# A change to a kernel

A Trainium2 kernel in raw Bass. Each change is traced through the code before it is run; then its result is given, and at the end why.

## The inputs

From the reference program:

~~~python
D_MODEL = 1024
BATCH = 1
SEQ = 256
DEPTH = 1
MLSTM_HEADS = 4
MLSTM_WIDTH = D_MODEL
MLSTM_HEAD_DIM = MLSTM_WIDTH // MLSTM_HEADS
MLSTM_CHUNK = 64
CONV_WIDTH = 4
ATTN_PATTERNS = ((128, 1), (512, 4), (2048, 16))
ATTN_GROUP_HEADS = 4
ATTN_HEAD_DIM = 128
ATTN_HEADS = ATTN_GROUP_HEADS * len(ATTN_PATTERNS)
ATTN_WIDTH = ATTN_HEADS * ATTN_HEAD_DIM
ATTN_OUT_WIDTH = ATTN_GROUP_HEADS * ATTN_HEAD_DIM
ATTN_BLOCK = 128
ALIBI_MAX_BIAS = 8.0
N_EXPERTS = 16
N_EXPERT_GROUPS = 4
EXPERTS_PER_GROUP = N_EXPERTS // N_EXPERT_GROUPS
TOP_K = 2
D_FF_EXPERT = 512
IN_SPLITS = (MLSTM_WIDTH, MLSTM_WIDTH, MLSTM_WIDTH, MLSTM_WIDTH, 2 * MLSTM_HEADS,
             ATTN_WIDTH, ATTN_WIDTH, ATTN_WIDTH, D_MODEL, D_MODEL)
IN_COLS = sum(IN_SPLITS)
EPS = 1e-6
kernel_name = "hybrid_mlstm_dilated_alibi_moe_block"
_drawn_inputs = setup_inputs
def setup_inputs(seed: int = 0) -> dict:
    key = jax.random.key(seed)
    ks = jax.random.split(key, 24)
    nrm = lambda k, shape, s: jax.random.normal(k, shape, jnp.float32) * s
    D, H = D_MODEL, MLSTM_HEADS
    i_b = nrm(ks[5], (DEPTH, H), 0.1)
    f_b = jnp.linspace(3.0, 6.0, H, dtype=jnp.float32)[None, :] + nrm(ks[6], (DEPTH, H), 0.1)
    return {
        "x": nrm(ks[0], (BATCH, SEQ, D), 1.0),
        "c": nrm(ks[1], (BATCH, D), 1.0),
        "ada_w": nrm(ks[2], (DEPTH, D, 6 * D), 0.5 * D ** -0.5),
        "ada_b": nrm(ks[3], (DEPTH, 6 * D), 0.02),
        "w_in": nrm(ks[4], (DEPTH, D, IN_COLS), D ** -0.5),
        "mlstm_conv": nrm(ks[7], (DEPTH, CONV_WIDTH, 2 * MLSTM_WIDTH), CONV_WIDTH ** -0.5),
        "mlstm_gate_b": jnp.concatenate([i_b, f_b], axis=-1),
        "mlstm_norm_g": 1.0 + nrm(ks[8], (DEPTH, MLSTM_WIDTH), 0.02),
        "w_branch_m": nrm(ks[9], (DEPTH, MLSTM_WIDTH, D), MLSTM_WIDTH ** -0.5),
        "w_branch_a": nrm(ks[10], (DEPTH, ATTN_OUT_WIDTH, D), ATTN_OUT_WIDTH ** -0.5),
        "w_out": nrm(ks[11], (DEPTH, D, D), D ** -0.5),
        "router_w": nrm(ks[12], (D, N_EXPERTS), D ** -0.5),
        "router_b": nrm(ks[13], (N_EXPERTS,), 0.01),
        "w_gate_e": nrm(ks[14], (DEPTH, N_EXPERTS, D, D_FF_EXPERT), D ** -0.5),
        "w_up_e": nrm(ks[15], (DEPTH, N_EXPERTS, D, D_FF_EXPERT), D ** -0.5),
        "w_down_e": nrm(ks[16], (DEPTH, N_EXPERTS, D_FF_EXPERT, D), D_FF_EXPERT ** -0.5),
        "norm_mix_g": 1.0 + nrm(ks[17], (DEPTH, D), 0.02),
        "norm_ffn_g": 1.0 + nrm(ks[18], (DEPTH, D), 0.02),
        "final_norm_g": 1.0 + nrm(ks[19], (D,), 0.02),
    }
def setup_inputs(seed=0):
    import zlib
    import numpy as np
    out = dict(_drawn_inputs(seed))
    spreads = {}
    factors = {'mlstm_norm_g': 8.0, 'norm_mix_g': 5.663, 'norm_ffn_g': 2.811, 'final_norm_g': 2.838}
    for name, (base, spread) in spreads.items():
        noise = np.random.default_rng([zlib.crc32(name.encode()), seed]).standard_normal(out[name].shape)
        drawn = base * np.exp(spread * noise) if base else spread * noise
        out[name] = __import__('jax').numpy.asarray(drawn.astype(out[name].dtype))
    for name, factor in factors.items():
        out[name] = (out[name] * factor).astype(out[name].dtype)
    return out
~~~

## The kernel

This version passes the check below. Parts that the changes do not touch are left out, as marked.

~~~python
import math
from contextlib import ExitStack
import concourse.bass as bass
from concourse import mybir
ALU = mybir.AluOpType
ACT = mybir.ActivationFunctionType
F32 = mybir.dt.float32
F32R = mybir.dt.float32r
I32 = mybir.dt.int32
AX_X = mybir.AxisListType.X
P = 128
D = 1024
KT = D // P
T = 256
TT = T // P
NB = 512
KB = 4
EPS = 1e-6
NEG = -1e30
MH, MD = 4, 256
AH, AD, AG = 12, 128, 3
AM = AH // AG
PATTERNS = ((128, 1), (512, 4), (2048, 16))
NE, FF = 16, 512
GROUPS, PER = 4, 4
SLOTS = 64
VISITS = T // SLOTS
RAW, RING = 4, 3
IF_AT = 4 * D
IF_N = 2 * MH
IN_GROUPS = (
    [("qk", c, True) for c in range(0, 2 * D, NB)]
    + [("vm", c, False) for c in range(2 * D, 3 * D, NB)]
    + [("qa", c, True) for c in range(IF_AT + IF_N, IF_AT + IF_N + 1536, NB)]
    + [("ka", c, True) for c in range(IF_AT + IF_N + 1536, IF_AT + IF_N + 3072, NB)]
    + [("va", c, False) for c in range(IF_AT + IF_N + 3072, IF_AT + IF_N + 4608, NB)]
    + [("o", c, False) for c in range(3 * D, 4 * D, NB)]
    + [("gm", c, True) for c in range(IF_AT + IF_N + 4608, IF_AT + IF_N + 4608 + D, NB)]
    + [("ga", c, True) for c in range(IF_AT + IF_N + 4608 + D, IF_AT + IF_N + 4608 + 2 * D, NB)]
)
GROUP_LIST = IN_GROUPS + [("bm", 0, True), ("bm", NB, True), ("ba", 0, True), ("ba", NB, True),
                          ("wo", 0, False), ("wo", NB, False)]
EARLY = 3
BLOCKS = [(_g, _h * KB, _h == 0, _h == 1) for _h in range(2) for _g in range(EARLY)]
for _g, (_kind, _c, _cm) in list(enumerate(GROUP_LIST))[EARLY:]:
    _halves = 1 if _kind == "ba" else 2
    for _h in range(_halves):
        BLOCKS.append((_g, _h * KB, _h == 0, _h == _halves - 1))
LAST_BLOCK = {g: b for b, (g, _, _, end) in enumerate(BLOCKS) if end}
NBLK = len(BLOCKS)
BLK_IN = 2 * len(IN_GROUPS)
AHEAD = RING - 1
CONV_AT = {3: (0, 0), 4: (0, 1), 5: (1, 0), 6: (1, 1), 7: (2, 0), 8: (3, 0), 9: (3, 1), 10: (2, 1)}
GATES_AT, CUMSUM_AT, GATE_T_AT, GATE_BACK_AT = 9, 11, 12, 13
SCORE_M_AT = [14 + 2 * h for h in range(MH)]
VALUE_M_AT = [15 + 2 * h for h in range(MH)]
M_SCALE_AT = 22
MASKS_AT = 24
SCORE_A_AT = [28, 31, 34, 37]
TURN_A_AT = [30, 33, 36, 39]
VALUE_A_AT = [31, 34, 37, 40]
M_OUT_AT = 35
M_TURN_AT = [BLK_IN - 2, BLK_IN - 1]
FFN_COL_AT, SHIFT_LOGIT_AT = (42, 43), 44
BCAST_AT = {45: 0, 46: 3}
ADA_FIRST = 8
ADA_REST = 16
ADA_PE = (0,)
ADA_DVE = (1, 4, 5, 2, 3, 6, 7)
ADA_AT = {s: ADA_FIRST + i for i, s in enumerate([12, 13, 14, 15, 17, 18, 19, 21, 22, 23, 25, 26, 27, 30, 33, 36])}
STREAM = ([("ada", a) for a in (0, 1, 4, 5)] + [("w", 0), ("w", 1), ("ada", 2), ("ada", 3), ("w", 2)]
          + [("ada", 6), ("ada", 7), ("w", 3)])
for _s in range(2, NBLK):
    if _s + AHEAD < NBLK:
        STREAM.append(("w", _s + AHEAD))
    if _s in ADA_AT:
        STREAM.append(("ada", ADA_AT[_s]))
POS = {item: n for n, item in enumerate(STREAM)}
CHUNKS = 8
PAIR_CHUNKS = (("gate", 0), ("up", 0), ("gate", 1), ("up", 1), ("down", 0), ("down", 1))
BODY = 8
def build(nc, A, out):
    with ExitStack() as ctx:
        base = (nc.sbuf_base + 63) // 64 * 64
        ctx.enter_context(nc.sbuf_tensor("arena", [P, (nc.sbuf_usable_end - base) // 4 - 32], F32))
        K = 1024
        def at(name, kib, shape, dt=F32):
            return nc.alloc_sbuf_tensor_at(name, shape, dt, offset=base + int(kib * K))
        small_at = [192 * K]
        def small(name, shape, dt=F32):
            n = 4
            for s in shape[1:]:
                n *= s
            t = nc.alloc_sbuf_tensor_at(name, shape, dt, offset=base + small_at[0])
            small_at[0] += (n + 31) // 32 * 32
            assert base + small_at[0] <= nc.sbuf_usable_end - 256, (name, small_at[0])
            return t
        def sem(name):
            return ctx.enter_context(nc.semaphore(name))
        raw = [at(f"raw{i}", 8 * i, [P, KB, NB]) for i in range(RAW)]
        hi = [at(f"hi{i}", 32 + 8 * i, [P, KB, NB], F32R) for i in range(RING)]
        lo = [at(f"lo{i}", 56 + 8 * i, [P, KB, NB], F32R) for i in range(RING)]
        u_hi = at("u_hi", 80, [P, KT, T], F32R)
        u_lo = at("u_lo", 88, [P, KT, T], F32R)
# ... lines 105 to 156 left out
        w_m = turned[:, 0, :]
        p_m = turned[:, 1, :]
        dist_i = turned[:, 2, 0:T].bitcast(I32)
        dist_m = turned[:, 0, 0:T].bitcast(I32)
        vec = small("vec", [P, 104])
        rows = turned[:, 1, 0:P]
        cs = small("cs", [P, KT])
        st = small("st", [P, 40])
        chan = small("chan", [P, 3, KT])
        w_if = small("w_if", [P, KT, IF_N])
        wif = small("wif", [P, KT, 2 * IF_N], F32R)
        gate_b = small("gate_b", [P, IF_N])
        gm = small("gm", [P, 12, TT, MH])
        neg_row = h_m[0:MH, 0, 0:T]
        run_row = small("run_row", [MH, T])
        am = small("am", [P, 8])
        rw = small("rw", [P, KT, NE])
        rb = small("rb", [P, NE])
        ffn_col = small("ffn_col", [P, 2, KT])
        logit_shift = small("logit_shift", [P, NE])
        w_pair = small("w_pair", [P, TT, 2])
        many = small("many", [P, 2])
        many_i = small("many_i", [P, 2], I32)
        ps = [ctx.enter_context(nc.psum_tensor(f"ps{i}", [P, 512], F32)) for i in range(8)]
        x_loaded, c_loaded, rows_loaded, small_loaded, bias_loaded = (sem(n) for n in (
            "x_loaded", "c_loaded", "rows_loaded", "small_loaded", "bias_loaded"))
        raw_loaded = [sem(f"raw_loaded{i}") for i in range(RAW)]
        ada_done, ada_turned = sem("ada_done"), sem("ada_turned")
        hi_ready, lo_ready, block_done = sem("hi_ready"), sem("lo_ready"), sem("block_done")
        evac_act, evac_dve = sem("evac_act"), sem("evac_dve")
        consts_ready, acc_zero = sem("consts_ready"), sem("acc_zero")
        pool_step, act_step, dve_step = sem("pool_step"), sem("act_step"), sem("dve_step")
        pe_side, act_side, dve_side = sem("pe_side"), sem("act_side"), sem("dve_side")
        qk_ready = sem("qk_ready")
        x_again, fin_loaded = sem("x_again"), sem("fin_loaded")
        ring_loaded = [sem(f"ring_loaded{i}") for i in range(CHUNKS)]
        onehot_ready, slots_turned, gathered, xe_ready, scat_ready = (sem(n) for n in (
            "onehot_ready", "slots_turned", "gathered", "xe_ready", "scat_ready"))
        gate_up_half = sem("gate_up_half")
        gate_up_done, sg_ready, he_ready, he_turned, he_t_ready, down_done, y_ready = (sem(n) for n in (
            "gate_up_done", "sg_ready", "he_ready", "he_turned", "he_t_ready", "down_done", "y_ready"))
        moe_done, out_ready, stored = (sem(n) for n in ("moe_done", "out_ready", "stored"))
        order = {"pe": [], "act": [], "dve": []}
        def plan():
            pe, act, dve = order["pe"], order["act"], order["dve"]
            pe += ["x_t", "vec_t", "mod_col0"]
            act += ["c_silu", "x_ss", "x_sqrt", "x_up", "u_hi0"]
            dve += ["x_var", "x_norm", "vec", "chan0", "u_f32_0", "u_lo0"]
            for s in range(NBLK):
                if s == 0:
                    dve += ["chan1", "u_f32_1"]
                if s == 1:
                    act += ["u_hi1", "wif_hi"]; dve += ["u_lo1", "wif_lo"]
                if s == EARLY - 1:
                    pe.append("mod_col1")
                if s in CONV_AT:
                    act.append(f"conv{s}")
                if s == GATES_AT:
                    pe.append("gates"); dve.append("gate_abs"); act += ["gate_exp", "gate_ln"]
# ... lines 216 to 270 left out
        made = {"pe": 0, "act": 0, "dve": 0}
        def after(eng, *events):
            for e in events:
                engine, count = where[e]
                eng.wait_ge(side_sem[engine], count)
        def event(ins, name):
            engine, count = where[name]
            made[engine] += 1
            assert made[engine] == count, (name, made[engine], count)
            ins.then_inc(side_sem[engine], 1)
        def stepper(eng, s):
            count = [0]
            def step(ins):
                count[0] += 1
                ins.then_inc(s, 1)
                eng.wait_ge(s, count[0])
            return step
        conv_order = [g for g, half in CONV_AT.values() if half == 1]
        def evac_engine(g):
            return "dve" if GROUP_LIST[g][0] in ("qk", "bm", "ba", "wo") else "act"
        def banks_of(g):
            n = g if g < EARLY else (g - EARLY) % 2
            return 2 * n, 2 * n + 1
        def evacuated(eng, g):
            e = evac_engine(g)
            groups = [x for x in range(len(GROUP_LIST)) if evac_engine(x) == e]
            if e == "dve":
                groups = conv_order + groups[len(conv_order):]
            eng.wait_ge(evac_dve if e == "dve" else evac_act, groups.index(g) + 1)
        def raw_here(eng, item):
            n = POS[item]
            eng.wait_ge(raw_loaded[n % RAW], 16 * (n // RAW + 1))
            return raw[n % RAW]
        def used_up(eng, item):
            kind, n = item
            if kind == "w":
                eng.wait_ge(lo_ready, n + 1)
            elif n in ADA_PE:
                eng.wait_ge(ada_turned, ADA_PE.index(n) + 1)
            else:
                eng.wait_ge(ada_done, ada_count(n))
        def ada_count(a):
            return ADA_DVE.index(a) + 1 if a < ADA_FIRST else a + 1 - len(ADA_PE)
        def block_source(item):
            kind, n = item
            if kind == "ada":
                c, h = n // 2, n % 2
                return A["ada_w"][0].rearrange("(p k) n -> p k n", k=KT)[:, KB * h:KB * (h + 1), c * NB:(c + 1) * NB]
            g, k0, _, _ = BLOCKS[n]
            name, c, _ = GROUP_LIST[g]
            w = {"bm": "w_branch_m", "ba": "w_branch_a", "wo": "w_out"}.get(name, "w_in")
            return A[w][0].rearrange("(k p) n -> p k n", p=P)[:, k0:k0 + KB, c:c + NB]
        def hm_bank(h, k):
            return ps[(0, 1, 4, 5)[2 * h + k // 2]][:, (k % 2) * T:(k % 2 + 1) * T]
        m_i, m_f, m_abs, m_lf, m_cum, m_ng, m_g, m_floor, m_den, m_ss, m_rec, m_tmp = range(12)
        block = ctx.enter_context(nc.Block())
        @block.sync
        def _(sp):
            sp.dma_start(cs[:], A["c"].rearrange("b (p k) -> (b p) k", k=KT)).then_inc(c_loaded, 16)
            sp.dma_start(x_in[:], A["x"][0].rearrange("(t p) n -> p t n", p=P)).then_inc(x_loaded, 16)
            for n, item in enumerate(STREAM):
                if n >= RAW:
                    used_up(sp, STREAM[n - RAW])
                sp.dma_start(raw[n % RAW][:], block_source(item)).then_inc(raw_loaded[n % RAW], 16)
                if item == ("w", EARLY + 1):
                    sp.wait_ge(acc_zero, 1)
                    sp.dma_start(mod[0:1, :, :], A["ada_b"][0:1, 2 * D:6 * D].rearrange("a (m n) -> a m n", m=4)
                                 ).then_inc(bias_loaded, 16)
                if item == ("w", BLK_IN + 4):
                    after(sp, "hm_t1")
                    sp.dma_start(x_res[:], A["x"][0].rearrange("(t p) n -> p t n", p=P)).then_inc(x_again, 16)
            matrices = {"gate": A["w_gate_e"][0], "up": A["w_up_e"][0], "down": A["w_down_e"][0]}
            per_pair = len(PAIR_CHUNKS)
            def load_half(c, h):
                matrix, m = PAIR_CHUNKS[c % per_pair]
                w = matrices[matrix][(2 * (c // per_pair) + m) % NE].rearrange("(k p) n -> p k n", p=P)
                k = w.shape[1] // 2
                dst = ring[c % CHUNKS][:].rearrange("p (k n) -> p k n", k=2 * k)
                sp.dma_start(dst[:, h * k:(h + 1) * k, :], w[:, h * k:(h + 1) * k, :]).then_inc(ring_loaded[c % CHUNKS], 16)
            def load_chunk(c):
                load_half(c, 0)
                load_half(c, 1)
            def refill(v, js):
                for j in js:
                    matrix, m = PAIR_CHUNKS[j % per_pair]
                    n = NE * v + (2 * (j // per_pair) + m + 1)
                    if matrix == "down":
                        sp.wait_ge(down_done, n)
                        load_chunk(CHUNKS + j)
                    elif matrix == "gate":
                        for h, used in enumerate((gate_up_half, gate_up_done)):
                            sp.wait_ge(used, n)
                            load_half(CHUNKS + j, h)
                            load_half(CHUNKS + j + 1, h)
            sp.wait_ge(block_done, BLK_IN + 4)
            load_chunk(0)
            load_chunk(1)
            after(sp, "y_lo1")
            load_chunk(2)
            for n in range(2):
                used_up(sp, STREAM[-1])
                load_chunk(3 + n)
            sp.wait_ge(block_done, NBLK)
            for c in range(5, CHUNKS):
                load_chunk(c)
            after(sp, "x1_1_t1")
            sp.dma_start(fin_g[:], A["final_norm_g"].rearrange("(a n) -> a n", a=1).broadcast_to([P, D])).then_inc(fin_loaded, 16)
            per_visit = 3 * NE
            refill(0, range(per_visit - CHUNKS))
            after(sp, "many")
            again = sp.value_load(many_i[0:1, 0:1], min_val=0, max_val=1)
            with sp.If(again == 1):
                refill(0, range(per_visit - CHUNKS, per_visit))
                with sp.Fori(1, VISITS - 1) as v:
                    refill(v, range(per_visit))
                refill(VISITS - 1, range(per_visit - CHUNKS))
            for t in range(TT):
                sp.wait_ge(out_ready, t + 1)
                sp.dma_start(out[0, t * P:(t + 1) * P, :], scratch[:, t, :]).then_inc(stored, 16)
            sp.wait_ge(stored, 16 * TT)
        @block.gpsimd
        def _(pool):
            step = stepper(pool, pool_step)
            step(nc.gpsimd.memset(ones[:], 1.0))
            step(nc.gpsimd.memset(neg_tri[:], 0.0))
            nc.gpsimd.affine_select(out=ident[:], in_=neg_tri[:], compare_op=ALU.not_equal, fill=1.0, base=0,
                                    pattern=[[-1, P]], channel_multiplier=1).then_inc(consts_ready, 1)
            nc.gpsimd.affine_select(out=tri_le[:], in_=ones[:], compare_op=ALU.is_ge, fill=0.0, base=0,
                                    pattern=[[1, P]], channel_multiplier=-1).then_inc(consts_ready, 1)
            pool.wait_ge(consts_ready, 2)
            nc.gpsimd.affine_select(out=neg_tri[:], in_=neg_tri[:], compare_op=ALU.is_ge, fill=NEG, base=0,
                                    pattern=[[1, P]], channel_multiplier=-1).then_inc(consts_ready, 1)
            nc.gpsimd.iota(dist_i, pattern=[[-1, T]], base=P, channel_multiplier=1).then_inc(consts_ready, 1)
            nc.gpsimd.memset(mod[:], 0.0).then_inc(acc_zero, 1)
            after(pool, "a_prob3")
            nc.gpsimd.iota(slot_id, pattern=[[1, SLOTS]], base=0, channel_multiplier=0,
                           allow_small_or_imprecise_dtypes=True).then_inc(consts_ready, 1)
            nc.gpsimd.affine_select(out=tri_lt, in_=ones[:], compare_op=ALU.is_ge, fill=0.0, base=-1,
                                    pattern=[[1, P]], channel_multiplier=-1).then_inc(consts_ready, 1)
        @block.scalar
        def _(act):
            A_ = nc.scalar.activation
            step = stepper(act, act_step)
            def split_hi(b):
                src = raw_here(act, ("w", b))
                if b >= RING:
                    act.wait_ge(block_done, b - RING + 1)
                nc.scalar.copy(hi[b % RING][:], src[:]).then_inc(hi_ready, 1)
            act.dma_start(rows[0:64, :], A["mlstm_conv"][0].rearrange("j (c p) -> (j c) p", p=P)).then_inc(rows_loaded, 16)
            act.dma_start(rows[64:72, :], A["norm_mix_g"][0].rearrange("(c p) -> c p", p=P)).then_inc(rows_loaded, 16)
            act.dma_start(rows[72:80, :], A["mlstm_norm_g"][0].rearrange("(c p) -> c p", p=P)).then_inc(rows_loaded, 16)
            act.dma_start(rows[80:96, :], A["ada_b"][0, 0:2 * D].rearrange("(c p) -> c p", p=P)).then_inc(rows_loaded, 16)
            act.dma_start(rows[96:104, :], A["norm_ffn_g"][0].rearrange("(c p) -> c p", p=P)).then_inc(rows_loaded, 16)
            act.wait_ge(c_loaded, 16)
            event(A_(cs[:], cs[:], ACT.Silu), "c_silu")
            act.wait_ge(x_loaded, 16)
            step(A_(h_m[:, 0, :], x_in[:, 0, :], ACT.Square, accum_out=st[:, 0:1]))
            event(A_(h_m[:, 0, :], x_in[:, 1, :], ACT.Square, accum_out=st[:, 1:2]), "x_ss")
            after(act, "x_var")
            event(A_(st[:, 4:6], st[:, 2:4], ACT.Sqrt), "x_sqrt")
            act.dma_start(w_if[:], A["w_in"][0].rearrange("(k p) n -> p k n", p=P)[:, :, IF_AT:IF_AT + IF_N]).then_inc(small_loaded, 16)
            act.dma_start(gate_b[:], A["mlstm_gate_b"][0:1, :].broadcast_to([P, IF_N])).then_inc(small_loaded, 16)
            act.dma_start(rw[:], A["router_w"].rearrange("(k p) n -> p k n", p=P)).then_inc(small_loaded, 16)
            act.dma_start(rb[:], A["router_b"].rearrange("(a n) -> a n", a=1).broadcast_to([P, NE])).then_inc(small_loaded, 16)
            after(act, "x_t")
            for n in range(4):
                ins = nc.scalar.copy(x_t[:, 2 * n:2 * n + 2, :], ps[4 + n][:].rearrange("p (c t) -> p c t", c=2))
            event(ins, "x_up")
            def u_split_hi(j):
                after(act, "x_up", f"chan{j}")
                for k in range(KB * j, KB * (j + 1)):
                    ins = A_(u_hi[:, k, :], x_t[:, k, :], ACT.Identity, scale=chan[:, 2, k:k + 1], bias=chan[:, 0, k:k + 1])
                event(ins, f"u_hi{j}")
            split_hi(0)
            u_split_hi(0)
            split_hi(1)
            for s in range(NBLK):
                if s + AHEAD < NBLK:
                    split_hi(s + AHEAD)
                if s == 1:
# ... lines 451 to 453 left out
                if s in CONV_AT:
# ... lines 455 to 459 left out
                    event(ins, f"conv{s}")
                if s - 1 in CONV_AT and CONV_AT[s - 1][1] == 1:
                    gq = CONV_AT[s - 1][0]
                    evacuated(act, gq)
                    A_(qk_m[:, 4 * gq:4 * gq + 4, :], qk_m[:, 4 * gq:4 * gq + 4, :], ACT.Silu).then_inc(qk_ready, 1)
                g, _, _, end = BLOCKS[s]
                kind, _, _ = GROUP_LIST[g]
                if end and evac_engine(g) == "act":
                    act.wait_ge(block_done, s + 1)
                    first = min(x for x, (n, _, _) in enumerate(GROUP_LIST) if n == kind)
                    j = g - first
                    banks = banks_of(g)
                    func = ACT.Sigmoid if kind in ("o", "gm", "ga") else ACT.Copy
                    if kind == "o" and j == 0:
                        after(act, "m_val3")
                    if kind == "gm" and j == 0:
                        after(act, "m_val3")
                    if kind == "qa" and j == 0:
                        after(act, "u_lo1")
                    dst = {"vm": v_m, "va": v_a, "o": sig_o, "qa": q_a, "ka": k_a, "gm": sig_gm, "ga": sig_ga}[kind]
                    for n, bank in enumerate(banks):
                        if kind in ("vm", "va", "o"):
                            view, src = dst[:, n, j * NB:(j + 1) * NB], ps[bank][:]
                        else:
                            view = dst[:, 4 * j + 2 * n:4 * j + 2 * n + 2, :]
                            src = ps[bank][:].rearrange("p (c t) -> p c t", c=2)
# ... lines 486 to 559 left out
            for t in range(TT):
                after(act, f"x1_1_t{t}", *(("x1_ss0",) if t == 0 else ("x1_ss1_t0",)))
                event(A_(squares[:], x_res[:, t, NB:D], ACT.Square, accum_out=st[:, 10 + t:11 + t]), f"x1_ss1_t{t}")
                after(act, f"x1_turn1_t{t}")
# ... lines 564 to 585 left out
                for s in range(2):
                    act.wait_ge(gate_up_done, n + (s + 1))
                    rows_s, rows_g = slice(64 * s, 64 * s + 64), slice(64 * (1 - s), 64 * (1 - s) + 64)
                    A_(sg[rows_s, :], ps[4 + s][rows_g, :], ACT.Silu).then_inc(sg_ready, 1)
                for s in range(2):
                    act.wait_ge(he_turned, n + (s + 1))
                    nc.scalar.copy(he_t[:, s], ps[6 - s][:, 0:FF // P * SLOTS].rearrange("p (k s) -> p k s", k=FF // P)
                                   ).then_inc(he_t_ready, 1)
            with act.Fori(0, NE // BODY) as i:
                for q in range(BODY // 2):
                    work_pair(i, q)
            after(act, "many")
            again = act.value_load(many_i[0:1, 0:1], min_val=0, max_val=1)
            with act.If(again == 1):
                with act.Fori(NE // BODY, VISITS * NE // BODY) as i:
                    for q in range(BODY // 2):
                        work_pair(i, q)
            A_(st[:, 31:32], st[:, 2:3], ACT.Sqrt)
            for t in range(TT):
                after(act, f"x2_t{t}")
                event(A_(x_hat[:, t, :], x_res[:, t, :], ACT.Square, accum_out=st[:, 16 + t:17 + t]), f"x2_ss{t}")
                after(act, f"x2_var{t}")
                event(A_(st[:, 20 + t:21 + t], st[:, 18 + t:19 + t], ACT.Sqrt), f"x2_sqrt{t}")
        @block.vector
        def _(dve):
            V = nc.vector
            step = stepper(dve, dve_step)
            ramp = rt[:, 15, 0, :]
            def split_lo(b):
                dve.wait_ge(hi_ready, b + 1)
                src = raw[POS[("w", b)] % RAW]
                V.tensor_tensor(lo[b % RING][:], src[:], hi[b % RING][:].bitcast(F32), ALU.subtract
                                ).then_inc(lo_ready, 1)
            def ada(a):
                src = raw_here(dve, ("ada", a))
                fresh = a < ADA_FIRST and (a % 2 == 0 or a - 1 in ADA_PE)
                if a % 2 and not fresh:
                    dve.wait_ge(ada_done, ada_count(a - 1))
                if a == ADA_FIRST:
                    dve.wait_ge(bias_loaded, 16)
                col = (a // 2) * NB
                dst = acc_a[:, col:col + NB] if a < ADA_FIRST else (
                    mod[:, (col - 2 * D) // D, (col % D):(col % D) + NB])
                for k in range(KB):
                    kk = KB * (a % 2) + k
                    if fresh and k == 0:
                        ins = V.tensor_scalar(dst, src[:, k, :], cs[:, kk:kk + 1], None, ALU.mult)
                    else:
                        ins = V.scalar_tensor_tensor(out=dst, in0=src[:, k, :], scalar=cs[:, kk:kk + 1], in1=dst,
                                                     op0=ALU.mult, op1=ALU.add)
                    if k < KB - 1:
                        step(ins)
                    else:
                        ins.then_inc(ada_done, 1)
            def inv_rms(ss, var, name):
                event(V.tensor_scalar(var, ss, 1.0 / D, EPS, ALU.mult, ALU.add), name)
            after(dve, "x_ss")
            inv_rms(st[:, 0:2], st[:, 2:4], "x_var")
            after(dve, "x_sqrt")
# ... lines 645 to 665 left out
            def u_split_lo(j):
                after(dve, f"u_f32_{j}", f"u_hi{j}")
                half = slice(KB * j, KB * (j + 1))
                event(V.tensor_tensor(u_lo[:, half, :], u_f32[:, half, :], u_hi[:, half, :].bitcast(F32), ALU.subtract),
                      f"u_lo{j}")
            ada(1)
            ada(4)
            ada(5)
            modulate(0, 1)
            split_lo(0)
            u_split_lo(0)
            split_lo(1)
            ada(2)
            ada(3)
            for s in range(NBLK):
                if s + AHEAD < NBLK and s != 1:
                    split_lo(s + AHEAD)
                if s == 0:
                    ada(6)
                    ada(7)
                    split_lo(EARLY)
                    modulate(1, 7)
                if s == 1:
                    u_split_lo(1)
                    after(dve, "wif_hi")
                    event(V.tensor_tensor(wif[:, :, IF_N:2 * IF_N], w_if[:], wif[:, :, 0:IF_N].bitcast(F32), ALU.subtract),
                          "wif_lo")
                if s in CONV_AT:
# ... lines 694 to 708 left out
                banks = banks_of(g)
                if end and kind in ("bm", "ba", "wo") and s < NBLK - 1:
                    dve.wait_ge(block_done, s + 1)
                if end and kind == "bm":
                    j = col // NB
                    for n, bank in enumerate(banks):
                        view = sig_gm[:, 4 * j + 2 * n:4 * j + 2 * n + 2, :]
                        ins = V.tensor_tensor(view, ps[bank][:].rearrange("p (c t) -> p c t", c=2), view, ALU.mult)
                    ins.then_inc(evac_dve, 1)
                if end and kind == "ba":
                    j = col // NB
                    for n, bank in enumerate(banks):
# ... lines 721 to 726 left out
                    after(dve, f"y_hi{j}")
                    event(V.tensor_tensor(y_lo[:, half, :], sig_gm[:, half, :], y_hi[:, half, :].bitcast(F32), ALU.subtract),
                          f"y_lo{j}")
                if end and kind == "wo":
                    j = col // NB
                    if j == 0:
# ... lines 733 to 748 left out
                        event(V.memset(zeros[:], 0.0), "zero")
                    else:
                        for t in range(TT):
                            if t == 0:
                                after(dve, "wo_t0")
                            else:
                                dve.wait_ge(block_done, s + 1)
                            ins = V.tensor_tensor(scratch[:, t, col:col + NB], ps[banks[t]][:], mod[:, 0, col:col + NB], ALU.mult)
                            if t == 0:
                                step(ins)
                            else:
                                ins.then_inc(evac_dve, 1)
                                evacuated(dve, g)
# ... lines 762 to 777 left out
                if s == GATES_AT:
# ... lines 779 to 792 left out
                    event(V.scalar_tensor_tensor(out=gm[:, m_lf], in0=gm[:, m_f], scalar=0.0, in1=gm[:, m_abs],
                                                 op0=ALU.min, op1=ALU.subtract), "lf")
                if s == CUMSUM_AT:
                    after(dve, "cumsum")
                    step(V.tensor_copy(gm[:, m_cum], ps[6][:, 0:TT * MH].rearrange("p (t h) -> p t h", t=TT)))
                    step(V.tensor_tensor(gm[:, m_g], gm[:, m_i], gm[:, m_cum], ALU.subtract))
                    event(V.tensor_scalar(gm[:, m_ng], gm[:, m_g], -1.0, None, ALU.mult), "neg_g")
                if s == GATE_T_AT:
# ... lines 801 to 803 left out
                if s == GATE_BACK_AT:
                    after(dve, "gate_back")
                    event(V.tensor_tensor(gm[:, m_tmp], ps[6][:, 0:TT * MH].rearrange("p (t h) -> p t h", t=TT),
                                          gm[:, m_cum], ALU.subtract), "m_neg")
                if s in SCORE_M_AT:
                    h = SCORE_M_AT.index(s)
# ... lines 810 to 830 left out
                if s in SCORE_A_AT:
# ... lines 832 to 835 left out
                    for n in range(AG):
# ... lines 837 to 840 left out
                        V.scalar_tensor_tensor(out=prob[:, n * P:(n + 1) * P], in0=ps[4][:, n * P:(n + 1) * P],
                                               scalar=AD ** -0.5, in1=bias_a[:, P:T], op0=ALU.mult, op1=ALU.add)
                        src = ps[5][:, n * T:(n + 1) * T] if n < 2 else ps[6][:, 0:T]
                        step(V.scalar_tensor_tensor(out=prob[:, 384 + n * T:384 + (n + 1) * T], in0=src,
                                                    scalar=AD ** -0.5, in1=bias_a[:], op0=ALU.mult, op1=ALU.add))
# ... lines 846 to 859 left out
                if s in M_TURN_AT:
                    h = M_TURN_AT.index(s)
                    after(dve, f"hm_hi{h}")
                    for k in range(KB):
                        kk = KB * h + k
                        ins = V.scalar_tensor_tensor(out=hm_lo[:, kk, :], in0=hm_bank(h, k), scalar=vec[:, 72 + kk:73 + kk],
                                                     in1=hm_hi[:, kk, :].bitcast(F32), op0=ALU.mult, op1=ALU.subtract)
                    event(ins, f"hm_lo{h}")
                if s == M_TURN_AT[1]:
                    after(dve, "ha_hi")
                    event(V.tensor_tensor(ha_lo[:], ha_f32[:], ha_hi[:].bitcast(F32), ALU.subtract), "ha_lo")
                if s == FFN_COL_AT[1]:
                    after(dve, "ffn_col")
# ... lines 873 to 906 left out
            def one_hot_first(src3, best, key, dst3, width):
                step(V.tensor_reduce(best, src3, AX_X, ALU.max))
                for t in range(TT):
                    ins = V.scalar_tensor_tensor(out=key[:, t, :], in0=src3[:, t, :], scalar=best[:, t:t + 1],
                                                 in1=ramp[:, 0:width], op0=ALU.is_equal, op1=ALU.mult)
                step(ins)
                step(V.tensor_reduce(best, key, AX_X, ALU.max))
                for t in range(TT):
                    ins = V.tensor_scalar(dst3[:, t, :], key[:, t, :], best[:, t:t + 1], None, ALU.is_equal)
                step(ins)
# ... lines 917 to 920 left out
            one_hot_first(gs3, best, key4, ing, GROUPS)
            step(V.tensor_scalar(ing, ing, 1.0, -NEG, ALU.subtract, ALU.mult))
            for t in range(TT):
                ins = V.tensor_tensor(rt[:, IN, t, :].rearrange("p (g j) -> p g j", g=GROUPS),
# ... lines 925 to 950 left out
            def build_onehot(p):
                V.tensor_copy(w_pair[:], comb_tab[:, :, bass.ds(2 * p, 2)])
                for t in range(TT):
                    for s in range(2):
                        ins = V.tensor_scalar(onehot[:, t, s * SLOTS:(s + 1) * SLOTS], slot_id,
                                              slot_tab[:, t, bass.ds(2 * p + s, 1)], None, ALU.is_equal)
                ins.then_inc(onehot_ready, 1)
            def evacuate_slots(p, side):
                dve.wait_ge(slots_turned, p + 1)
                V.tensor_copy(scat[side][:], ps[6][:, 0:T + 2]).then_inc(scat_ready, 1)
            def weigh(n, s, side):
                dve.wait_ge(sg_ready, n + (s + 1))
                rows_s = slice(64 * s, 64 * s + 64)
                V.scalar_tensor_tensor(out=he[rows_s, :], in0=ps[4 + s][rows_s, :], scalar=scat[side][rows_s, T + s:T + s + 1],
                                       in1=sg[rows_s, :], op0=ALU.mult, op1=ALU.mult).then_inc(he_ready, 1)
            def work_pair(i, q):
# ... lines 967 to 972 left out
                for s in range(2):
                    dve.wait_ge(down_done, n + (s + 1))
                    for h in range(2):
                        ins = V.tensor_copy(y_e[64 * s:64 * s + 64, h * NB:(h + 1) * NB],
                                            ps[7 if s == 0 else 4][64 * h:64 * h + 64, :])
                    ins.then_inc(y_ready, 1)
            dve.wait_ge(consts_ready, 6)
# ... lines 980 to 1006 left out
        def _(pe):
            mm, tr = nc.tensor.matmul, nc.tensor.transpose
            pe.wait_ge(consts_ready, 2)
            def ada_pe(a):
                src = raw_here(pe, ("ada", a))
                for c in range(KB):
                    n = (a // 2) * KB + c
                    for k in range(KB):
                        kk = KB * (a % 2) + k
                        ins = mm(ps[1][:, n:n + 1], src[:, k, c * P:(c + 1) * P], cs[:, kk:kk + 1],
                                 start=(a == 0 and c == 0 and k == 0), stop=False, skip_group_check=True)
                ins.then_inc(ada_turned, 1)
            def mod_columns(j, m, bank):
                pe.wait_ge(ada_done, ada_count((1, 5, 3, 7)[2 * j + m]))
                for c in range(KB):
                    n = KT * m + KB * j + c
                    ins = mm(ps[bank][:, n:n + 1], acc_a[:, n * P:(n + 1) * P], ones[:, 0:1],
                             start=(j == 1 and m == 0 and c == 0), stop=True, skip_group_check=True)
                if m == 1:
                    event(ins, f"mod_col{j}")
            after(pe, "c_silu")
            ada_pe(0)
            after(pe, "x_norm")
            for k in range(KT):
                for t in range(TT):
                    ins = tr(ps[4 + k // 2][:, (k % 2) * T + t * P:(k % 2) * T + (t + 1) * P],
                             x_in[:, t, k * P:(k + 1) * P], ident[:])
            event(ins, "x_t")
            pe.wait_ge(rows_loaded, 80)
            event(tr(ps[0][:, 0:104], rows[0:104, :], ident[0:104, 0:104]), "vec_t")
            mod_columns(0, 0, 1)
            mod_columns(0, 1, 1)
            for s, (g, k0, first, end) in enumerate(BLOCKS):
                kind, _, channel_major = GROUP_LIST[g]
                if s == 0:
                    after(pe, "u_lo0", "x_up")
                if s == EARLY:
                    after(pe, "u_lo1")
                if first and g >= EARLY:
                    evacuated(pe, g - EARLY if g < EARLY + 2 else g - 2)
                if g == 21:
                    after(pe, f"hm_lo{k0 // KB}")
                if g == 23:
                    after(pe, "ha_lo")
                if g == 25:
                    after(pe, f"y_lo{k0 // KB}")
                x_hi, x_lo = {"bm": (hm_hi, hm_lo), "ba": (ha_hi, ha_lo), "wo": (y_hi, y_lo)}.get(kind, (u_hi, u_lo))
                pe.wait_ge(lo_ready, s + 1)
                w_hi, w_lo = hi[s % RING], lo[s % RING]
                banks = banks_of(g)
                if channel_major:
                    for c in range(4):
                        dst = ps[banks[c // 2]][:, (c % 2) * T:(c % 2 + 1) * T]
                        cols = slice(c * P, (c + 1) * P)
                        for k in range(KB):
                            for n, (w, x) in enumerate(((w_hi, x_hi), (w_hi, x_lo), (w_lo, x_hi))):
                                ins = mm(dst, w[:, k, cols], x[:, k0 + k, :],
                                         start=(first and c % 2 == 0 and k == 0 and n == 0),
                                         stop=(end and k == KB - 1 and n == 2), skip_group_check=True)
                else:
                    for t in range(TT):
                        rows_t = slice(t * P, (t + 1) * P)
                        for k in range(KB):
                            for n, (w, x) in enumerate(((w_hi, x_hi), (w_hi, x_lo), (w_lo, x_hi))):
                                ins = mm(ps[banks[t]][:], x[:, k0 + k, rows_t], w[:, k, :],
                                         start=(first and k == 0 and n == 0), stop=(end and k == KB - 1 and n == 2))
                        if s == NBLK - 1 and t == 0:
                            event(ins, "wo_t0")
                ins.then_inc(block_done, 1)
                if s == EARLY - 2:
                    mod_columns(1, 0, 7)
                if s == EARLY - 1:
                    mod_columns(1, 1, 7)
                if s in (GATES_AT - 1, GATES_AT):
                    after(pe, "wif_lo")
                    t = s - (GATES_AT - 1)
                    at_t = t * 2 * IF_N
# ... lines 1084 to 1105 left out
                if s in SCORE_M_AT:
                    h = SCORE_M_AT.index(s)
                    if h == 0:
                        pe.wait_ge(qk_ready, 4)
                        after(pe, "m_neg")
                        evacuated(pe, 2)
                    else:
                        after(pe, f"m_p{h - 1}")
                    mm(ps[4][:, 0:T], ident[0:MH, h:h + 1].broadcast_to([MH, P]), run_row[:], start=True, stop=True)
# ... lines 1115 to 1120 left out
                if s in VALUE_M_AT:
                    h = VALUE_M_AT.index(s)
                    after(pe, f"m_p{h}")
                    if h == 0:
                        evacuated(pe, 5)
                    else:
                        after(pe, f"m_num{h - 1}")
                    for t, parts in ((0, ((0, 0),)), (1, ((P, 0), (2 * P, 1)))):
# ... lines 1129 to 1143 left out
                if s in VALUE_A_AT:
                    h = VALUE_A_AT.index(s)
                    after(pe, f"a_turned{h}")
                    if h:
                        after(pe, f"a_out{h - 1}")
                    else:
                        evacuated(pe, 14)
                        after(pe, "m_num3")
# ... lines 1152 to 1157 left out
                if s in SCORE_A_AT:
                    h = SCORE_A_AT.index(s)
                    if h == 0:
                        evacuated(pe, 11)
                        after(pe, "m_p3", "masks")
                    else:
                        after(pe, f"a_turned{h - 1}")
                    for n in range(AG):
                        head = n * AM + h
                        mm(ps[4][:, n * P:(n + 1) * P], q_a[:, head, 0:P], k_a[:, head, 0:P], start=True, stop=True)
                        dst = ps[5][:, n * T:(n + 1) * T] if n < 2 else ps[6][:, 0:T]
                        ins = mm(dst, q_a[:, head, P:T], k_a[:, head, :], start=True, stop=True)
                    event(ins, f"a_score{h}")
                if s in M_TURN_AT:
                    h = M_TURN_AT.index(s)
                    if h == 0:
                        after(pe, "h_m")
                        evacuated(pe, 19)
                    else:
                        after(pe, "a_turned3")
                    for k in range(KB):
# ... lines 1179 to 1197 left out
                if s in BCAST_AT:
                    i = BCAST_AT[s]
                    after(pe, *(("hm_lo1",) if i == 0 else ("logit_shift",)))
                    for n in range(2):
                        ins = mm(ps[4 + 2 * (i % 2) + n][:], ones[:], mod[:, i, n * NB:(n + 1) * NB], start=True, stop=True)
# ... lines 1203 to 1209 left out
            def logits(t, h):
                for k in range(KB):
                    ins = mm(ps[0][:, t * NE:(t + 1) * NE], x_res_t[h][:, k, t * P:(t + 1) * P], rw_scaled[:, KB * h + k, :],
                             start=(t == 0 and h == 0 and k == 0), stop=(h == 1 and k == KB - 1), skip_group_check=True)
                return ins
            evacuated(pe, 25)
            after(pe, "x1_turned0", "mod3")
# ... lines 1217 to 1240 left out
            def turn_slots():
                for t in range(TT):
                    tr(ps[6][:, t * P:(t + 1) * P], onehot[:, t, :], ident[:])
                for t in range(TT):
                    ins = mm(ps[6][:, T:T + 2], onehot[:, t, :], w_pair[:, t, :], start=(t == 0), stop=(t == TT - 1))
                ins.then_inc(slots_turned, 1)
            def gather(j):
                for k in range(KB):
                    for t in range(TT):
                        ins = mm(ps[5 + 2 * j][:, k * P:(k + 1) * P], x_hat[:, t, (KB * j + k) * P:(KB * j + k + 1) * P],
                                 onehot[:, t, :], start=(t == 0), stop=(t == TT - 1))
                ins.then_inc(gathered, 1)
            def scatter(side, t):
                for h in range(2):
                    ins = mm(ps[2 * t + h][:], scat[side][:, t * P:(t + 1) * P], y_e[:, h * NB:(h + 1) * NB],
                             start=False, stop=False, skip_group_check=True)
                return ins
            def chunk(i, q, matrix, m, k):
                c = len(PAIR_CHUNKS) * q + PAIR_CHUNKS.index((matrix, m))
                pe.wait_ge(ring_loaded[c % CHUNKS], 32 * (3 * BODY // CHUNKS) * i + 32 * (c // CHUNKS + 1))
                return ring[c % CHUNKS][:].rearrange("p (k n) -> p k n", k=k)
            def gate_up(i, q, s):
                w_gate, w_up = chunk(i, q, "gate", s, KT), chunk(i, q, "up", s, KT)
                up, gate = ps[4 + s][64 * s:64 * s + 64, :], ps[4 + s][64 * (1 - s):64 * (1 - s) + 64, :]
                for k in range(KT):
                    x = xe_t[:, k, s * SLOTS:(s + 1) * SLOTS]
                    mm(gate, x, w_gate[:, k, :], start=(k == 0), stop=(k == KT - 1))
                    ins = mm(up, x, w_up[:, k, :], start=(k == 0), stop=(k == KT - 1))
                    if k == KT // 2 - 1:
                        ins.then_inc(gate_up_half, 1)
                ins.then_inc(gate_up_done, 1)
            def turn_he(n, s):
                pe.wait_ge(he_ready, n + (s + 1))
                half = slice(64 * s, 64 * s + 64)
                for k in range(FF // P):
                    ins = mm(ps[6 - s][:, k * SLOTS:(k + 1) * SLOTS], he[half, k * P:(k + 1) * P], ident[half, half],
                             start=True, stop=True)
                ins.then_inc(he_turned, 1)
            def down(i, q, n, s):
                pe.wait_ge(he_t_ready, n + (s + 1))
                w_down = chunk(i, q, "down", s, FF // P)
                for k in range(FF // P):
                    for h in range(2):
                        ins = mm(ps[7 if s == 0 else 4][64 * h:64 * h + 64, :], he_t[:, s, k, :], w_down[:, k, h * NB:(h + 1) * NB],
                                 start=(k == 0), stop=(k == FF // P - 1))
                ins.then_inc(down_done, 1)
# ... lines 1287 to 1316 left out
_INS = ["x", "c", "ada_w", "ada_b", "w_in", "mlstm_conv", "mlstm_gate_b", "mlstm_norm_g", "w_branch_m", "w_branch_a",
        "w_out", "router_w", "router_b", "w_gate_e", "w_up_e", "w_down_e", "norm_mix_g", "norm_ffn_g", "final_norm_g"]
_OUTS = [((1, 256, 1024), "float32")]
def kernel(**inputs):
# ... lines 1321 to 1326 left out
    for name in _INS:
        a = _np.ascontiguousarray(inputs[name])
        arrays[f"in_{name}_dram"] = a
        aps[name] = nc.dram_tensor(f"in_{name}_dram", a.shape, _mybir.dt.from_np(a.dtype), kind="ExternalInput").ap()
    shape, dtype = _OUTS[0]
    out = nc.dram_tensor("out_0_dram", shape, _mybir.dt.from_np(_np.dtype(dtype)), kind="ExternalOutput").ap()
    build(nc, aps, out)
    r = _run(nc, [arrays], core_ids=[0])
    return r.results[0]["out_0_dram"]
~~~

## The check

Each version is built for the chip and then run in the instruction-level simulator with its race detector on. The run must end, and the outputs must be finite and agree with the reference within bounds. A version can fail by a data race, a semaphore race, a deadlock, NaN or inf, wrong values, a read of memory that it has not written, or a refusal by the build. The simulator fills memory that was never written with NaN and refuses most reads of bytes that still belong to an earlier tile.

## Change 1, to the kernel above

~~~diff
--- before.py
+++ after.py
@@ -50,6 +50,8 @@
 NBLK = len(BLOCKS)
 BLK_IN = 2 * len(IN_GROUPS)
 AHEAD = RING - 1
+def pool_splits(b):
+    return b % 3 == 2 and b < BLK_IN
 CONV_AT = {3: (0, 0), 4: (0, 1), 5: (1, 0), 6: (1, 1), 7: (2, 0), 8: (3, 0), 9: (3, 1), 10: (2, 1)}
 GATES_AT, CUMSUM_AT, GATE_T_AT, GATE_BACK_AT = 9, 11, 12, 13
 SCORE_M_AT = [14 + 2 * h for h in range(MH)]
@@ -183,6 +185,7 @@
         raw_loaded = [sem(f"raw_loaded{i}") for i in range(RAW)]
         ada_done, ada_turned = sem("ada_done"), sem("ada_turned")
         hi_ready, lo_ready, block_done = sem("hi_ready"), sem("lo_ready"), sem("block_done")
+        lo_ready_pool = sem("lo_ready_pool")
         evac_act, evac_dve = sem("evac_act"), sem("evac_dve")
         consts_ready, acc_zero = sem("consts_ready"), sem("acc_zero")
         pool_step, act_step, dve_step = sem("pool_step"), sem("act_step"), sem("dve_step")
@@ -301,10 +304,13 @@
             n = POS[item]
             eng.wait_ge(raw_loaded[n % RAW], 16 * (n // RAW + 1))
             return raw[n % RAW]
+        def low_ready(eng, b):
+            same = sum(pool_splits(x) == pool_splits(b) for x in range(b + 1))
+            eng.wait_ge(lo_ready_pool if pool_splits(b) else lo_ready, same)
         def used_up(eng, item):
             kind, n = item
             if kind == "w":
-                eng.wait_ge(lo_ready, n + 1)
+                low_ready(eng, n)
             elif n in ADA_PE:
                 eng.wait_ge(ada_turned, ADA_PE.index(n) + 1)
             else:
@@ -402,6 +408,13 @@
                                     pattern=[[1, P]], channel_multiplier=-1).then_inc(consts_ready, 1)
             nc.gpsimd.iota(dist_i, pattern=[[-1, T]], base=P, channel_multiplier=1).then_inc(consts_ready, 1)
             nc.gpsimd.memset(mod[:], 0.0).then_inc(acc_zero, 1)
+            def split_lo(b):
+                pool.wait_ge(hi_ready, b + 1)
+                nc.gpsimd.tensor_tensor(lo[b % RING][:], raw[POS[("w", b)] % RAW][:], hi[b % RING][:].bitcast(F32),
+                                        ALU.subtract).then_inc(lo_ready_pool, 1)
+            for b in range(BLK_IN):
+                if pool_splits(b):
+                    split_lo(b)
             after(pool, "a_prob3")
             nc.gpsimd.iota(slot_id, pattern=[[1, SLOTS]], base=0, channel_multiplier=0,
                            allow_small_or_imprecise_dtypes=True).then_inc(consts_ready, 1)
@@ -612,6 +625,8 @@
             step = stepper(dve, dve_step)
             ramp = rt[:, 15, 0, :]
             def split_lo(b):
+                if pool_splits(b):
+                    return
                 dve.wait_ge(hi_ready, b + 1)
                 src = raw[POS[("w", b)] % RAW]
                 V.tensor_tensor(lo[b % RING][:], src[:], hi[b % RING][:].bitcast(F32), ALU.subtract
@@ -1051,7 +1066,7 @@
                 if g == 25:
                     after(pe, f"y_lo{k0 // KB}")
                 x_hi, x_lo = {"bm": (hm_hi, hm_lo), "ba": (ha_hi, ha_lo), "wo": (y_hi, y_lo)}.get(kind, (u_hi, u_lo))
-                pe.wait_ge(lo_ready, s + 1)
+                low_ready(pe, s)
                 w_hi, w_lo = hi[s % RING], lo[s % RING]
                 banks = banks_of(g)
                 if channel_major:
~~~

### Trace

1. The diff, hunk by hunk.
 - A module function `pool_splits(b)` returns `b % 3 == 2 and b < BLK_IN`.
 - One new semaphore, `lo_ready_pool`.
 - `low_ready(eng, b)` counts the blocks of b's own class up to b and waits on that class's semaphore. `used_up` calls it for "w" items, so it guards refills of `raw`.
 - Pool gains a `split_lo` loop between `memset(mod)` and `after(pool, "a_prob3")`. It reads `raw` and `hi`, writes `lo` and increments `lo_ready_pool`.
 - DVE's `split_lo` returns early for Pool's blocks.
 - PE waits with `low_ready(pe, s)` instead of `lo_ready, s + 1`.

2. The constants. IN_GROUPS has 4+2+3+3+3+2+2+2 = 21 entries, so BLK_IN = 42. GROUP_LIST has 27 groups; "ba" groups have one half, so NBLK = 54 - 2 = 52. Pool's blocks are 2, 5, ..., 41, which is 14 blocks, all in `lo[2]`, `hi[2]`. DVE keeps 38, with 44, 47 and 50 among them, also in slot 2.

3. Does every wait match its counter? DVE splits in the order 0, 1, then at s=0 block 2 (skipped) and `split_lo(EARLY)` = 3. At s=1 `s != 1` skips; at s=2 it takes 4, at s=3 it returns for 5, at s=4 it takes 6. So `lo_ready` reads 1, 2, 3, 4, 5 after blocks 0, 1, 3, 4, 6. `low_ready` asks 3 for b=3 (0, 1, 3), 4 for b=4 and 5 for b=6. For b=2 and 5 it asks `lo_ready_pool` 1 and 2; for b=41 it asks 14. For b=44 it asks 45 - 14 = 31, and for b=51 it asks 38, the total. Each semaphore has one incrementing engine that goes in ascending b, so the counts name the right block.

4. Could a wait on `lo_ready_pool` be met by the wrong increment, given that consecutive Pool instructions do not hold back the Q7 cores? Pool issues block 5 only after `pool.wait_ge(hi_ready, b + 1)` = 6. ACT raises that after `act.wait_ge(block_done, b - RING + 1)` = 3, and PE finishes block 2 only after `lo_ready_pool` 1. Two Pool splits are therefore never in flight together.

5. Is Pool's read of `raw` ordered behind the DMA? `split_hi` takes `raw_here(act, ("w", b))` and then increments `hi_ready` on the copy that reads that buffer. Pool's wait of b+1 follows both. The refill waits in `used_up` for Pool's own increment: stream item 12, ("w", 4), reuses the buffer of item 8, ("w", 2), and asks `lo_ready_pool` 1. The hi copy precedes that increment as well.

6. Is `lo[2]` free when Pool writes it? For b=5, hi_ready 6 implies block_done 3, so PE has completed blocks 0 to 2, the last reader. For b=41, hi_ready 42 implies block_done 39, so block 38 is done. In the other direction, ACT writes `hi[2]` for block 5 only after block 2, for which PE waited on Pool's read. At the handover, DVE writes `lo[2]` for block 44 after hi_ready 45, hence block_done 42, hence block 41 and Pool's count of 14. Those orders stay closed across the change of engine.

7. Block 2 is the one first write with no `block_done` behind it: might an earlier tenant of those bytes have been protected by DVE program order? The arena lines 105 to 156 are left out. The printed offsets give `lo[2]` 72 to 80 KiB, below `u_hi` at 80. What is printed helps: hi_ready 3 comes after ACT's `u_split_hi(0)`, which waits "x_up" and "chan0", themselves behind "x_t". DVE's `ada(6)`, `ada(7)` and `modulate(1, 7)` already ran after the former `split_lo(2)`, so operands of theirs written before it could not share those bytes. No printed line shows an alias here.

8. Does Pool start late enough for its own constants and early enough for others? The consts, `dist_i` and the `mod` memset come first, so `acc_zero` is raised before any new wait. The SP bias load at ("w", 4) needs `acc_zero`, which is met.

9. Deadlock at the front: w2 is stream item 8 and needs item 4, w0, consumed. That takes DVE's lo_ready 1, which needs hi_ready 1. ACT's `split_hi(2)` at s=0 needs only the raw load. Pool then raises 1 and w4 may load. DVE goes on to `ada(6)` without Pool; PE block 2 waits for Pool, and Pool waits for nothing of block 2. In the middle, Pool at b=20 waits for hi_ready 21, behind block_done 18: only older blocks. The chain always points to a lower block.

10. Deadlock at the tail: `slot_id` and `tri_lt` now also follow block 41's split. That needs ACT at s=39, since `split_hi(s + AHEAD)` gives 41. The printed wait on their count, `dve.wait_ge(consts_ready, 6)`, stands after DVE's block loop, so no block depends on them among the printed lines. Pool was free to be late before too, since only `a_prob3` bounded its start, so the later write opens no new overlap.

11. SP's late loads: `used_up(sp, STREAM[-1])` is ("w", 51), class DVE, count 38. Does it still cover Pool's raw reads before ring chunks 3 and 4 load? DVE's block 51 needs hi_ready 52, hence block_done 49, and PE had to pass `lo_ready_pool` 14 at s=41. Chunks 0 and 1 wait on block_done 46, past the same point.

12. Operand legality. All three operands are SBUF, so the rule that GpSimd never touches PSUM is kept. Shapes are [P, 4, 512] throughout, starting at partition 0, with `hi` bitcast to F32 and an F32R output, exactly as DVE wrote it. On the Trainium skill's GPSIMD page elementwise tensor_tensor is an ordinary though slower op; each core works on its own 16 partitions. The skill does not say how GpSimd rounds an F32R output; the output tile declares that type, and any rounding here touches a small residual.

13. Values and port. raw minus hi is the same subtraction. DVE instructions with two SBUF inputs contend with GpSimd reads, which by the Trainium skill's SBUF page blocks one engine for an instruction; that costs time, not order. One more semaphore among the few dozen printed stays below the 256 on the core, of which some are reserved.

14. Weighing. Counts, ring reuse, raw refills and wait chains all close. The riskiest access is Pool's write of `lo[b % RING]` while PE may be reading the previous tenant; it is closed by `act.wait_ge(block_done, b - RING + 1)` reached through `hi_ready`. The residual doubt is the hidden arena for block 2 and the F32R output on Pool. The forecast is that the version passes.

Verdict before the run: it passes the check (chance of passing: 88 in 100).

### Result

The version passed the check. It also gave the right result on a Trainium2 chip.

## Why change 1 passed

A near version failed with a data race:

~~~text
RaceCondition: Single-core race (core 0)
WRITE(ring4_88) without proper synchronization with prior op READ(raw2_51) which is Pool instruction #31, but this WRITE is only synchronized with Pool instructions through #30. The current op is SDMA packets on HWDGE queue of SP (qSPDynamicHW) engines 0,1,2,3,4,5,6,7,8,9,10,11,12,13,14,15 (#88 on engine 0).
Prior Instruction I-837 :  PL TensorTensor wait:S[hi_ready]>=51 out=[dt.float32r@lo2_58_set:[[2048, 128], [1, 2048]]] in=[dt.float32@raw2_51_set:[[2048, 128], [1, 2048]], dt.float32@hi2_55_set:[[2048, 128], [1, 2048]]] op=AluOpType.subtract  update:S[lo_ready_pool]++1
[cut]
~~~

From that version to this one:

~~~diff
--- before.py
+++ after.py
@@ -52,5 +52,5 @@
 AHEAD = RING - 1
 def pool_splits(b):
-    return b % 3 == 2
+    return b % 3 == 2 and b < BLK_IN
 CONV_AT = {3: (0, 0), 4: (0, 1), 5: (1, 0), 6: (1, 1), 7: (2, 0), 8: (3, 0), 9: (3, 1), 10: (2, 1)}
 GATES_AT, CUMSUM_AT, GATE_T_AT, GATE_BACK_AT = 9, 11, 12, 13
@@ -421,7 +421,4 @@
             nc.gpsimd.affine_select(out=tri_lt, in_=ones[:], compare_op=ALU.is_ge, fill=0.0, base=-1,
                                     pattern=[[1, P]], channel_multiplier=-1).then_inc(consts_ready, 1)
-            for b in range(BLK_IN, NBLK):
-                if pool_splits(b):
-                    split_lo(b)
         @block.scalar
         def _(act):
~~~

The tightest place is where SP loads expert weights into `ring` without waiting for the last block's matmuls. `used_up(sp, STREAM[-1])` names block 51, a DVE block because 51 % 3 = 0, so `low_ready` waits on `lo_ready` alone. In this version blocks 42 to 51 are all DVE's. The count asked is 38, DVE's total, and DVE issues block 51 after block 50, each split incrementing `lo_ready`. Pool's last split is block 41. DVE's block 51 stands behind hi_ready 52, hence block_done 49, and PE passed `lo_ready_pool` 14 before block 41.

The near version lacked `and b < BLK_IN`, and its second loop gave Pool blocks 44, 47 and 50. The message shows it: the Pool read of `raw2_51` waits `hi_ready` >= 51, which is block 50 (stream item 74, 74 % 4 = 2), and the writer is `ring4_88`, likely a half of chunk 4. `lo_ready` for block 51 says nothing about that read. Through block_done 49 it reaches only block 47, which likely is Pool instruction #30. `ring` sharing bytes with `raw` is shown by the message, not by printed lines. The rule, a wait on one engine's counter does not cover another engine's read unless a chain of waits before the increment reaches that read, comes from the code and the message.

The trace in hindsight. The forecast was right. Step 11 decided it: it asked whether `used_up(sp, STREAM[-1])` still covers Pool's raw reads and closed it with block_done 49 and count 14. Step 14 ranked Pool's `lo` write as the riskiest access; the near run points instead to the `raw` buffer reused by `ring`. Step 7 rested on left-out arena lines and on the left-out `modulate`; step 10 spoke only of printed lines. The pass settles both doubts for the simulator. The rounding of Pool's F32R output, left open in step 12, is settled by the right result on the chip as well as by the check.

To carry over. When some blocks of a loop move to another engine with its own counter, check every wait that used the last block's count to free a buffer: that wait, or another wait passed before the buffer is rewritten, must still reach the other engine's last read of that buffer, directly or through a chain of waits before the increment.
